# A change to a kernel

A Trainium2 kernel in raw Bass. Each change is traced through the code before it is run; then its result is given, and at the end why.

## The inputs

From the reference program:

~~~python
D_MODEL = 1024
BATCH = 1
SEQ = 256
DEPTH = 2
GRID_W = 64
CTX_LEN = 256
N_HEADS = 16
QK_NOPE = 64
QK_ROPE = 32
ROPE_FREQS = QK_ROPE // 4
V_HEAD = 64
Q_LORA = 256
KV_LORA = 128
ROPE_THETA = 10000.0
ATTN_DIM = N_HEADS * V_HEAD
SM_SCALE = (QK_NOPE + QK_ROPE) ** -0.5
Q_BLOCK = 128
F_GROUPS = 4
F_GROUP_DIM = 128
FOURIER_DIM = F_GROUPS * F_GROUP_DIM
OFF_KV = Q_LORA
OFF_KR = OFF_KV + KV_LORA
OFF_F = OFF_KR + QK_ROPE
OFF_G = OFF_F + FOURIER_DIM
IN_COLS = OFF_G + 2 * D_MODEL
D_FF = 2816
N_EXPERTS = 8
TOP_K = 2
D_FF_EXPERT = 3584
N_DENSE = (DEPTH + 1) // 2
N_MOE = DEPTH // 2
ALPHA = (2 * DEPTH) ** 0.25
BETA = (8 * DEPTH) ** -0.25
LN_EPS = 1e-6
RMS_EPS = 1e-6
kernel_name = "hybrid_mla_fnet_moe_diffusion_block"
_drawn_inputs = setup_inputs
def setup_inputs(seed: int = 0) -> dict:
    key = jax.random.key(seed)
    ks = jax.random.split(key, 32)
    def nrm(k, shape, scale):
        return jax.random.normal(k, shape, jnp.float32) * scale
    D = D_MODEL
    return {
        "x": nrm(ks[0], (BATCH, SEQ, D), 1.0),
        "c": nrm(ks[1], (BATCH, D), 1.0),
        "ctx": nrm(ks[2], (BATCH, CTX_LEN, D), 1.0),
        "c_ctx": nrm(ks[3], (D,), 1.0),
        "w_mod": nrm(ks[4], (DEPTH, D, 6 * D), 0.5 * D ** -0.5),
        "b_mod": nrm(ks[5], (DEPTH, 6 * D), 0.02),
        "w_in": nrm(ks[6], (DEPTH, D, IN_COLS), D ** -0.5),
        "g_q": 1.0 + nrm(ks[7], (DEPTH, Q_LORA), 0.02),
        "w_uq": nrm(ks[8], (DEPTH, Q_LORA, N_HEADS * (QK_NOPE + QK_ROPE)), Q_LORA ** -0.5),
        "g_kv": 1.0 + nrm(ks[9], (DEPTH, KV_LORA), 0.02),
        "w_uk": nrm(ks[10], (DEPTH, KV_LORA, N_HEADS * QK_NOPE), KV_LORA ** -0.5),
        "w_uv": nrm(ks[11], (DEPTH, KV_LORA, N_HEADS * V_HEAD), BETA * KV_LORA ** -0.5),
        "w_ao": nrm(ks[12], (DEPTH, ATTN_DIM, D), ATTN_DIM ** -0.5),
        "w_fo": nrm(ks[13], (DEPTH, FOURIER_DIM, D), BETA * FOURIER_DIM ** -0.5),
        "w_out": nrm(ks[14], (DEPTH, D, D), BETA * D ** -0.5),
        "ln1_g": 1.0 + nrm(ks[15], (DEPTH, D), 0.02),
        "ln1_b": nrm(ks[16], (DEPTH, D), 0.02),
        "ln2_g": 1.0 + nrm(ks[17], (DEPTH, D), 0.02),
        "ln2_b": nrm(ks[18], (DEPTH, D), 0.02),
        "w_ff_gate": nrm(ks[19], (N_DENSE, D, D_FF), D ** -0.5),
        "w_ff_up": nrm(ks[20], (N_DENSE, D, D_FF), BETA * D ** -0.5),
        "w_ff_down": nrm(ks[21], (N_DENSE, D_FF, D), BETA * D_FF ** -0.5),
        "w_router": nrm(ks[22], (N_MOE, D, N_EXPERTS), D ** -0.5),
        "b_router": nrm(ks[23], (N_MOE, N_EXPERTS), 0.01),
        "w_e_gate": nrm(ks[24], (N_MOE, N_EXPERTS, D, D_FF_EXPERT), D ** -0.5),
        "w_e_up": nrm(ks[25], (N_MOE, N_EXPERTS, D, D_FF_EXPERT), BETA * D ** -0.5),
        "w_e_down": nrm(ks[26], (N_MOE, N_EXPERTS, D_FF_EXPERT, D), BETA * D_FF_EXPERT ** -0.5),
    }
def setup_inputs(seed=0):
    import zlib
    import numpy as np
    out = dict(_drawn_inputs(seed))
    spreads = {}
    factors = {'ctx': 8.0,
     'c_ctx': 8.0,
     'b_mod': 8.0,
     'g_q': 8.0,
     'w_uq': 8.0,
     'g_kv': 8.0,
     'w_uk': 8.0,
     'w_uv': 6.343,
     'w_ao': 6.248,
     'b_router': 57.254}
    for name, (base, spread) in spreads.items():
        noise = np.random.default_rng([zlib.crc32(name.encode()), seed]).standard_normal(out[name].shape)
        drawn = base * np.exp(spread * noise) if base else spread * noise
        out[name] = __import__('jax').numpy.asarray(drawn.astype(out[name].dtype))
    for name, factor in factors.items():
        out[name] = (out[name] * factor).astype(out[name].dtype)
    return out
~~~

## The kernel

This version passes the check below. Parts that the changes do not touch are left out, as marked.

~~~python
from contextlib import ExitStack
import numpy as np
import concourse.bass as bass
from concourse import mybir
ALU = mybir.AluOpType
ACT = mybir.ActivationFunctionType
AX = mybir.AxisListType
F32 = mybir.dt.float32
F32R = mybir.dt.float32r
I32 = mybir.dt.int32
U32 = mybir.dt.uint32
P = 128
D = 1024
KD = D // P
# ... lines 15 to 18 left out
DEPTH = 2
HEADS = 16
NOPE = 64
ROPE = 32
QK = NOPE + ROPE
VH = 64
# ... lines 25 to 31 left out
OFF_G = OFF_F + FG * FC
# ... lines 33 to 35 left out
D_FE = 3584
# ... lines 37 to 44 left out
NFC = D_FE // 512
JOB_CHUNKS = 6 * NFC
E_SLOTS = SLOTS + 2
assert JOB_CHUNKS % E_SLOTS == 0 and JOB_CHUNKS % HIS == 0
LIGHT = {"h": P // 2, "q": P // 4}
HALVES = {c: P // m for c, m in LIGHT.items()}
SECOND = P // 2
HEAVY = P + SECOND
# ... lines 53 to 65 left out
S_GQ = S_C + 2 * KD
S_GKV = S_GQ + 2 * DEPTH
# ... lines 68 to 95 left out
BLOCKS = {True: block_order("hhqhqhqhqhhqqq"), False: block_order("q" * NFC)}
def expert_plan(two):
    after = [[] for _ in range(JOB_CHUNKS)]
    amid = [[] for _ in range(JOB_CHUNKS)]
    def put(t, *steps):
        after[t].extend(steps)
    def light(c, b, gate, up, down):
        put(gate, ("lgate", c, b))
        put(up, ("lup", c, b))
        amid[down].append(("lturn", c, b))
        put(down, ("ldown", c, b))
# ... lines 107 to 114 stand in the diff
    put(8, ("turn_sel",))
    put(9, ("turn_lsel", first))
    if two:
        put(10, ("turn_lsel", "q"))
    for i, (c, b) in enumerate(BLOCKS[two]):
        if two:
            at = 3 * i + (i < NFC)
            light(c, b, at, at + 1, at + 2)
        else:
            light(c, b, 6 * b + 1, 6 * b + 2, 6 * b + 4)
    if two:
        put(33, ("spread", "h", 0))
        amid[34].append(("spread", "h", 1))
        put(34, ("spread", "h", 2))
        amid[35].append(("spread", "h", 3))
    for fc in range(NFC):
        up = CHUNK_OF[("up", fc, 0)]
        put(up, ("sig", fc))
        if two:
            put(up + 1, ("sig2", fc))
        put(up + 2, ("act", fc))
    for fc in range(NFC):
        t = 6 * fc + 5 if fc < NFC - 1 else JOB_CHUNKS - 4
        put(t, ("turn", fc))
# ... lines 139 to 145 stand in the diff
        plan.append(("second", t))
        if t and ("low", t - 1) not in plan:
            plan.append(("low", t - 1))
        plan += amid[t]
        plan.append(("high", t))
        plan += after[t]
    return plan + [("low", JOB_CHUNKS - 1)]
def body_chunks(plan):
    chunks, freed = [], []
    for step in plan:
# ... lines 156 to 159 left out
        elif step[0] in ("lgate", "lup", "ldown"):
# ... lines 161 to 174 left out
def ring_chunks(w):
# ... lines 176 to 184 left out
    for l in range(DEPTH):
# ... lines 186 to 199 left out
        for u, (kind, jj) in enumerate(MERGE):
            src, k, c0 = {"ga": (w_in, KD, OFF_G), "gf": (w_in, KD, OFF_G + D), "ao": (w["w_ao"][l], KD, 0),
# ... lines 202 to 227 left out
def merged_plan(l):
# ... lines 229 to 238 left out
    for i in range(len(tiles) + 4):
# ... lines 240 to 249 left out
        g, at = divmod(i, per_group)
# ... lines 251 to 255 left out
def build(nc, w, out):
    ctx = ExitStack()
    with ctx:
        def sem(name):
            return ctx.enter_context(nc.semaphore(name))
# ... lines 261 to 276 left out
        reg_a = ctx.enter_context(nc.sbuf_tensor("reg_a", [P, 4096], F32))
# ... lines 278 to 280 left out
        lat_kv = ctx.enter_context(nc.sbuf_tensor("lat_kv", [P, NTOK], F32))
        at_lat = nc.sbuf_base - 4 * NTOK
        lat_q = ctx.enter_context(nc.sbuf_tensor("lat_q", [P, 2, NTOK], F32))
# ... lines 284 to 287 left out
        gate1 = ctx.enter_context(nc.sbuf_tensor("gate1", [P, 2, D], F32))
        gate2 = ctx.enter_context(nc.sbuf_tensor("gate2", [P, 2, D], F32))
        c_act = ctx.enter_context(nc.sbuf_tensor("c_act", [P, KD, 32], F32))
        modcol = ctx.enter_context(nc.sbuf_tensor("modcol", [P, DEPTH, 4, KD, 2], F32))
# ... lines 292 to 298 left out
        psum = ctx.enter_context(nc.psum_tensor("psum", [P, 8, 512], F32))
# ... lines 300 to 325 left out
        xn = reg_a[:, 2048:4096].rearrange("p (b n) -> p b n", b=2)
# ... lines 327 to 360 left out
        xg_mod = gate1[:, :, 0:512]
# ... lines 362 to 372 left out
        xn_of = [xn, reg_q[:, 10240:12288].rearrange("p (b n) -> p b n", b=2), xn_2, xn]
        at = [0]
        def part(n):
            at[0] += n
            return reg_q[:, at[0] - n:at[0]]
        e_sig, e_tmp, e_a = part(512), part(512), part(512)
        e_sig2, e_tmp2, e_a2 = part(256), part(256), part(256)
        l_sig, l_tmp, l_a = part(256), part(256), part(256)
        a2_t = part(4 * P).rearrange("p (b i n) -> p b i n", b=2, i=2)
        la_t = part(2 * P).rearrange("p (i n) -> p i n", i=2)
        x2 = part(KD * SECOND).rearrange("p (k n) -> p k n", k=KD)
# ... lines 384 to 391 stand in the diff
        at[0] = 8192
        gate_l = {"h": part(512), "q": part(256)}
        route_c = part(R_END)
# ... lines 395 to 401 left out
        rt = part(1460)
# ... lines 403 to 436 left out
        def job_counts(eng):
            eng.wait_ge(route_ready, 1)
            twos = eng.value_load(n_jobs_i[0:1, 0:1], min_val=1, max_val=3)
            ones = eng.value_load(n_jobs_i[0:1, 1:2], min_val=1, max_val=8)
            return twos, ones, eng.snap(twos + ones)
        def slot_at(at, top=NSLOT - 1):
            return nc.s_assert_within(at, 0, top, skip_runtime_bounds_check_because=
                                      "the loops' counts add up to fewer than NSLOT slots")
        def in_body(eng, two, g, twos):
            if two:
                return g * BODY[True], g * TURNS[True]
            return (eng.snap(g * BODY[False] + twos * (BODY[True] - BODY[False])),
# ... lines 449 to 454 stand in the diff
        slot_free = sem("slot_free")
        hi_ok = sem("hi_ok")
        lo_dve, lo_pool = sem("lo_dve"), sem("lo_pool")
# ... lines 458 to 496 left out
        fg_mm, fu_mm, fg_sig, fa_done = sem("fg_mm"), sem("fu_mm"), sem("fg_sig"), sem("fa_done")
        fd_mm = sem("fd_mm")
        r_mm, r_taken, route_ready = sem("r_mm"), sem("r_taken"), sem("route_ready")
# ... lines 500 to 506 stand in the diff
        at_mm, at_ok, at_lo_ok = sem("at_mm"), sem("at_ok"), sem("at_lo_ok")
        turn2_mm, a2t_ok = sem("turn2_mm"), sem("a2t_ok")
        st_mm, st_ok = sem("st_mm"), sem("st_ok")
        x_scaled, y_gated = sem("x_scaled"), sem("y_gated")
        y_zero, yhi_ok, y_dve, y2_ok = sem("y_zero"), sem("yhi_ok"), sem("y_dve"), sem("y2_ok")
# ... lines 512 to 518 stand in the diff
        l_st_mm, l_st_ok = of_light("l_st_mm"), of_light("l_st_ok")
        l_sc_mm, l_sc_ok = of_light("l_sc_mm"), of_light("l_sc_ok")
        chunks = ring_chunks(w)
        n_static = len(chunks)
        index_of = {name: n for n, (name, _) in enumerate(chunks)}
        arrive = []
        per_slot = [0] * max(RING.values())
        for n, (_, dmas) in enumerate(chunks):
            per_slot[n % SLOTS] += 16 * len(dmas)
            arrive.append(per_slot[n % SLOTS])
        is_split = [name[0] in SPLIT for name, _ in chunks]
# ... lines 530 to 566 left out
        def _(sp):
# ... lines 568 to 576 left out
            def load(n):
# ... lines 578 to 582 left out
                for c0, shape, src in chunks[n][1]:
                    sp.dma_start(slot_view(n, c0, shape), src).then_inc(landed[n % SLOTS], 16)
# ... lines 585 to 599 left out
            def pair_body(two, g, twos, total):
                base, _ = in_body(sp, two, g, twos)
                at = {"e": g, **{c: slot_at(light_at(two, c, g, twos, total)) for c in (("h", "q") if two else ("q",))}}
# ... lines 603 to 620 left out
            twos, ones, total = job_counts(sp)
# ... lines 622 to 630 left out
        def _(pe):
            pending = []
            def mm(o, lhs, rhs, start, stop, sig=None, free=None, **kw):
                ins = pe.matmul(o, lhs, rhs, start=start, stop=stop, **kw)
                if free is not None:
                    pending.append(free)
                if sig is not None:
                    ins.then_inc(sig, 1)
                elif pending:
                    ins.then_inc(pending.pop(0), 1)
                return ins
# ... lines 642 to 690 left out
            def turn_first(t):
# ... lines 692 to 695 left out
                for half in range(2):
# ... lines 697 to 699 left out
                    ins.then_inc(xn_turned[half], 1)
            def turn_tiles(use):
                _, _, tiles = ln_uses[use]
                for i, t in enumerate(tiles):
                    n = tiles_before[use] + i
                    pe.wait_ge(xn_ready, n + 1)
                    for half in range(2):
# ... lines 707 to 712 left out
                        ins.then_inc(xn_turned[half], 1)
# ... lines 714 to 775 left out
            def attention(l):
# ... lines 777 to 780 left out
                def fill(g, i):
# ... lines 782 to 796 left out
                    elif i in (1, 2):
                        c0 = 4 * ROPE + (i - 1) * P
# ... lines 799 to 801 left out
                    elif i in (3, 5):
                        c0 = 0 if i == 3 else P
# ... lines 804 to 813 left out
                def score(c):
                    u, g, h, _, s, qt = tiles[c]
# ... lines 816 to 834 left out
                def pv(u):
# ... lines 836 to 840 left out
                    for k in range(nt):
                        for h in range(2):
                            c0 = (2 * pair + h) * VH
# ... lines 844 to 855 left out
            def merge(l):
# ... lines 857 to 859 left out
                for u, (kind, jj) in enumerate(MERGE):
# ... lines 861 to 866 left out
                    for i in range(2):
# ... lines 868 to 872 left out
                        for k in range(kn):
# ... lines 874 to 877 left out
                            elif kind == "ao":
                                part = (k >= 4) + (k >= 7)
# ... lines 880 to 890 left out
            def output_projection(l):
                pe.wait_ge(mod_done, mod_at[(l, 11)] + 1)
                for dh in range(2):
                    for kk in range(2):
# ... lines 895 to 898 left out
                        for i, t in enumerate(range(t0[l], TT)):
                            cols = slice(t * P, (t + 1) * P)
# ... lines 901 to 906 left out
            def dense_mixer():
# ... lines 908 to 924 left out
                for dh in range(2):
                    for i, (fg, n) in enumerate(DOWN):
# ... lines 927 to 933 left out
                        for f, t in order:
                            pe.wait_ge(as_hi, dh * FT + f + 1)
                            pe.wait_ge(as_lo, dh * FT + f + 1)
                            cols = slice(t * P, (t + 1) * P)
# ... lines 938 to 941 left out
            def router():
# ... lines 943 to 949 left out
                mm(psum[:, 2, 0:NE], tri, taken[:, 0, :], start=True, stop=True)
                mm(psum[:, 3, 0:NE], one.to_broadcast([P, P]), taken[:, 0, :], start=True, stop=False)
                mm(psum[:, 3, 0:NE], tri, taken[:, 1, :], start=False, stop=True)
# ... lines 953 to 970 stand in the diff
                rows = slice(dh * SECOND, (dh + 1) * SECOND)
                mm(psum[:, bank, :], sel_slot[:, t, :], y_hi[:, cols], start=True, stop=False)
                mm(psum[:, bank, :], sel_slot[:, t, :], y_lo[:, cols], start=False, stop=not two,
# ... lines 974 to 976 left out
            def spread(c, n, banks):
                t, dh = divmod(n, 2)
                m = LIGHT[c]
                for i, bank in enumerate(banks):
                    at = len(banks) * dh + i
# ... lines 982 to 984 left out
            def pair_body(two, g, twos, total):
                base, turns = in_body(pe, two, g, twos)
                j42, j7 = g * JOB_CHUNKS, g * NFC
# ... lines 988 to 995 left out
                def second(t):
                    kind, fc, h = JOB_ORDER[t]
                    slot = arrived_at("e", t)
                    if kind == "gate" and h == 0:
# ... lines 1000 to 1006 stand in the diff
                        pe.wait_ge(a2t_ok, j7 + (fc + 1))
                        v = e_slot[slot].rearrange("p (f n) -> p f n", f=2)
                        for f in range(2):
                            side, i = divmod(2 * h + f, 2)
                            for dh in range(2):
                                end = f == 1 and dh == 1
                                mm(psum[dh * SECOND:(dh + 1) * SECOND, 6, :],
                                   a2_t[:, fc % 2, i, side * SECOND:(side + 1) * SECOND],
                                   v[:, f, dh * 512:(dh + 1) * 512], start=(fc == 0 and h == 0 and f == 0),
                                   stop=(fc == NFC - 1 and h == 1 and f == 1), sig=second_mm if end else None,
# ... lines 1017 to 1019 left out
                    c0 = 0 if kind == "gate" else 256
# ... lines 1021 to 1038 left out
                def high(t):
                    kind, fc, h = JOB_ORDER[t]
                    if h == 0:
                        if kind == "down":
                            pe.wait_ge(at_ok, j7 + (fc + 1))
                            pe.wait_ge(at_lo_ok, j7 + (fc + 1))
# ... lines 1045 to 1047 left out
                        elif fc:
                            pe.wait_ge(e_tmp_ok if kind == "gate" else a_ok, j7 + fc)
# ... lines 1050 to 1067 left out
                def light(c, kind, b):
                    m = LIGHT[c]
                    tiles = HALVES[c]
                    wide = 512 // tiles
                    for h in range(2):
                        slot = arrived_at(c, CHUNK_OF[(kind, b, h)])
                        if kind == "down":
                            v = e_slot[slot].rearrange("p (f n) -> p f n", f=2)
                            per = wide // P
                            cols = D // tiles
# ... lines 1078 to 1085 left out
                        else:
                            v = e_slot[slot].rearrange("p (k n) -> p k n", k=4)
                            c0 = 0 if kind == "gate" else wide
                            for k in range(4):
                                for i in range(tiles):
                                    end = k == 3 and i == tiles - 1
                                    mm(psum[i * m:(i + 1) * m, 7, c0:c0 + wide], x_l[c][:, 4 * h + k, :],
                                       v[:, k, i * wide:(i + 1) * wide], start=(h == 0 and k == 0),
                                       stop=(h == 1 and k == 3), sig=w_used if end else None, skip_group_check=True)
                first = "h" if two else "q"
                for step in PLANS[two]:
# ... lines 1097 to 1099 left out
                            second(step[1])
                    elif op == "low":
                        low_part(step[1])
# ... lines 1103 to 1117 stand in the diff
                            pe.wait_ge(l_add_ok["q"], j7 + 1)
                            pe.wait_ge(l_st_ok["q"], g + 1)
                            pe.wait_ge(sc_ok, g * 4 + 3)
                        elif c == "q":
                            pe.wait_ge(l_sc_ok["q"], g * 4 + n)
                        elif n == 0:
                            pe.wait_ge(a2t_ok, j7 + 5)
                            pe.wait_ge(l_add_ok["h"], j7 + NFC)
# ... lines 1126 to 1145 left out
                    elif op == "turn_lsel":
# ... lines 1147 to 1149 left out
                        else:
                            pe.wait_ge(l_st_ok[first], g + 1)
                        for t in range(2):
                            ins = pe.transpose(psum[:, 3, t * P:(t + 1) * P], sel_tok_l[c][:, t, :], ident)
                        ins.then_inc(l_st_mm[c], 1)
                    elif op == "lgate":
                        _, c, b = step
                        i = BLOCKS[two].index((c, b))
                        if i:
                            c0, b0 = BLOCKS[two][i - 1]
                            pe.wait_ge(l_add_ok[c0], j7 + (b0 + 1 + (c0 == "q")))
                        else:
                            pe.wait_ge(l_add_ok["q"], j7 + 1)
                        if b == 0:
                            pe.wait_ge(l_x_ok[c], g + 1)
                        light(c, "gate", b)
                    elif op == "lup":
                        _, c, b = step
                        light(c, "up", b)
                    elif op == "lturn":
                        _, c, b = step
                        pe.wait_ge(l_a_ok[c], j7 + (b + 1))
# ... lines 1172 to 1174 left out
                    elif op == "ldown":
                        _, c, b = step
                        pe.wait_ge(l_at_ok[c], j7 + (b + 1))
                        light(c, "down", b)
                    elif op == "turn":
                        fc = step[1]
                        if fc == 0:
                            pe.wait_ge(l_x_ok["q"], g + 1)
# ... lines 1183 to 1186 left out
                        pe.wait_ge(a_ok, j7 + (fc + 1))
# ... lines 1188 to 1190 left out
                    elif op == "turn2":
                        fc = step[1]
                        pe.wait_ge(at_ok, j7 + (fc + 1))
                        pe.wait_ge(at_lo_ok, j7 + (fc + 1))
                        pe.wait_ge(a2_ok, j7 + (fc + 1))
                        for i in range(2):
                            ins = pe.transpose(psum[:, 3, i * P:(i + 1) * P], e_a2[:, i * P:(i + 1) * P], ident)
# ... lines 1198 to 1203 stand in the diff
            pe.wait_ge(c_ready, 1)
            turn_first(0)
            turn_first(1)
# ... lines 1207 to 1219 left out
                if l == 0:
                    dense_mixer()
                    turn_tiles(2)
# ... lines 1223 to 1231 stand in the diff
                pair_body(False, pe.snap(i + twos), twos, total)
# ... lines 1233 to 1239 stand in the diff
                    pe.wait_ge(y_dve, 2 * total + n + 1)
                scatter(n, (6, 7, 4, 5)[n], False)
                if n >= 2:
# ... lines 1243 to 1245 left out
        def _(act):
# ... lines 1247 to 1314 left out
            def modulate_first(half):
                act.wait_ge(mod_done, 2 * half + 2)
# ... lines 1317 to 1336 left out
            for l in range(DEPTH):
                a = q0[l]
                for i in range(3):
                    act.wait_ge(in_mm, 8 * l + i + 1)
                    if i < 2:
                        dst, gcol, c0 = lat_q[:, i, a:NTOK], S_GQ + 2 * l + i, a
                    else:
                        dst, gcol, c0 = lat_kv[:, :], S_GKV + l, 0
                    act.activation(dst, psum[:, i, c0:NTOK], ACT.Copy, scale=small[:, gcol:gcol + 1])
                    act.activation(squares[:, i, c0:NTOK], psum[:, i, c0:NTOK], ACT.Square).then_inc(in_act, 1)
# ... lines 1347 to 1394 left out
                def turned(c):
                    u, g, _, h, s, qt = tiles[c]
# ... lines 1397 to 1478 left out
            for c in LIGHT:
                m, wide = LIGHT[c], D // HALVES[c]
                for i in range(HALVES[c]):
                    ins = act.activation(gate_l[c][i * m:(i + 1) * m, :],
                                         gate2[i * m:(i + 1) * m, 1, i * wide:(i + 1) * wide], ACT.Copy)
# ... lines 1484 to 1499 stand in the diff
                act.activation(xg_hi[:, 0:4, :].rearrange("p k n -> p (k n)"), xg_mod[:, 0, :], ACT.Copy)\
                   .then_inc(xg_act, 1)
            def outputs_hi(i):
# ... lines 1503 to 1505 left out
            def pair_body(two, g):
                base, turns = in_body(act, two, g, twos)
                j42, j7 = g * JOB_CHUNKS, g * NFC
# ... lines 1509 to 1516 left out
                for step in PLANS[two]:
# ... lines 1518 to 1521 left out
                    elif op == "sig":
                        fc = step[1]
                        act.wait_ge(w_used, used(two, base, "e", "gate", fc))
                        if fc:
                            act.wait_ge(a_ok, j7 + fc)
                        act.activation(e_sig, psum[:, 0, :], ACT.Sigmoid).then_inc(e_sig_ok, 1)
                    elif op == "sig2":
                        fc = step[1]
                        act.wait_ge(second_mm, j42 + (CHUNK_OF[("up", fc, 1)] + 1))
                        if fc:
                            act.wait_ge(a2_ok, j7 + fc)
                        act.activation(e_sig2, psum[:, 2, 0:256], ACT.Sigmoid).then_inc(s2_ok, 1)
                    elif op == "turn":
                        fc = step[1]
                        act.wait_ge(at_mm, j7 + (fc + 1))
                        act.activation(at_hi[:, fc % 2, :, :].rearrange("p f n -> p (f n)"), psum[:, 3, :], ACT.Copy)\
                           .then_inc(at_ok, 1)
                    elif op == "turn2":
                        fc = step[1]
                        act.wait_ge(turn2_mm, j7 + (fc + 1))
                        act.activation(a2_t[:, fc % 2, :, :].rearrange("p i n -> p (i n)"), psum[:, 3, 0:2 * P], ACT.Copy)\
                           .then_inc(a2t_ok, 1)
                    elif op == "lup":
                        _, c, b = step
                        wide = 512 // HALVES[c]
                        act.wait_ge(w_used, used(two, base, c, "up", b))
                        act.activation(l_sig[:, 0:wide], psum[:, 7, 0:wide], ACT.Sigmoid).then_inc(l_sig_ok[c], 1)
                    elif op == "lturn":
                        _, c, b = step
                        n = 512 // HALVES[c] // P
                        act.wait_ge(l_turn_mm[c], j7 + (b + 1))
# ... lines 1553 to 1565 left out
        def _(dve):
# ... lines 1567 to 1571 left out
            def mod_take(b):
# ... lines 1573 to 1575 left out
                if cb in GATE_BLOCKS:
                    gate = gate1 if cb < 6 else gate2
                    c0 = (cb % 2) * 512
                    dve.tensor_copy(gate[:, 0, c0:c0 + 512], psum[:, 5, :])
                    dve.tensor_copy(gate[:, 1, c0:c0 + 512], psum[:, 6, :]).then_inc(mod_done, 1)
                else:
# ... lines 1582 to 1585 left out
                    dve.scalar_tensor_tensor(out=dst, in0=src, scalar=float(m % 2), in1=bias, op0=ALU.add,
                                             op1=ALU.add).then_inc(mod_done, 1)
# ... lines 1588 to 1603 left out
            def modulate(l, which, t, n):
                dve.wait_ge(xn_turned[1], n + 1)
                s, m = t // 2, 2 * (which - 1)
                if (l, which) == (0, 2):
                    cols = slice(t * P, (t + 1) * P)
# ... lines 1609 to 1617 left out
            def norm_b(use, t, n):
                _, _, tiles = ln_uses[use]
# ... lines 1620 to 1624 left out
            def residual(t, dh, y, gate):
                cols = slice(dh * 512, (dh + 1) * 512)
# ... lines 1627 to 1654 left out
            def modulate_first(half):
                dve.wait_ge(mod_done, 2 * half + 2)
# ... lines 1657 to 1675 left out
            for l in range(DEPTH):
# ... lines 1677 to 1691 left out
                dve.tensor_tensor(k_rope[64:96, :], rope_a[64:96, :], rope_b[64:96, :], ALU.add).then_inc(kr_sum, 1)
# ... lines 1693 to 1828 left out
            dve.memset(y_l["q"], 0.0).then_inc(l_add_ok["q"], 1)
# ... lines 1830 to 1834 left out
            dve.wait_ge(l_add_ok["q"], 1)
# ... lines 1836 to 1855 left out
            dve.tensor_tensor(taken[:, :, :], hot[:, :, 0, :], hot[:, :, 1, :], ALU.add).then_inc(r_taken, 1)
# ... lines 1857 to 1890 left out
            link(dve.tensor_scalar(place_j[:, :, NE:NJOB], place_j[:, :, 0:NE], -float(HEAVY), 0.0, ALU.add, ALU.max))
            for t in range(2):
                to_slots(job_at[:, 0, t, :], place_j[:, t, :])
            dve.tensor_scalar(job_at[:, 1, :, :], job_at[:, 0, :, :], -float(P + 1), None, ALU.add)
            link(dve.tensor_scalar(job_at[:, 0, :, :], job_at[:, 0, :, :], -1.0, None, ALU.add))
            twos, ones, total = job_counts(dve)
            def select(two, i):
                at = bass.ds(slot_at(i), 1)
                for t in range(2):
                    ins = dve.tensor_scalar(sel_tok[:, t, :], iota, job_at[:, 0, t, at], None, ALU.is_equal)
                if two:
# ... lines 1902 to 1914 stand in the diff
                dve.tensor_copy(hi[1], xg_mod[:, 1, :]).then_inc(xd_ok, 1)
                dve.wait_ge(xd_ok, i * 2 + 2)
                low(lo[1], xg_mod[:, 1, :], hi[1])
                dve.wait_ge(xg_act, i + 1)
                low(lo[0], xg_mod[:, 0, :], hi[0]).then_inc(xg_dve, 1)
            def weigh(n, src, at, done):
# ... lines 1921 to 1924 left out
                dve.scalar_tensor_tensor(out=acc, in0=src,
                                         scalar=job_w[:, t, bass.ds(slot_at(at, NSLOT), 1)],
                                         in1=acc, op0=ALU.mult, op1=ALU.add).then_inc(done, 1)
            def outputs_lo(base, i):
# ... lines 1929 to 1932 left out
                for dh in range(2):
                    dve.wait_ge(yhi_ok, 2 * i + (dh + 1))
                    cols = slice(dh * 512, (dh + 1) * 512)
                    low(y_lo[:, cols], psum[:, 4 + dh, :], y_hi[:, cols]).then_inc(y_dve, 1)
            def pair_body(two, g, i=None):
                base, _ = in_body(dve, two, g, twos)
                j42, j7 = g * JOB_CHUNKS, g * NFC
# ... lines 1940 to 1946 left out
                def light_select(c):
                    at = bass.ds(slot_at(light_at(two, c, g, twos, total)), 1)
                    for t in range(2):
                        ins = dve.tensor_scalar(sel_tok_l[c][:, t, :], iota_l[c], job_at[:, 0, t, at], None, ALU.is_equal)
                    ins.then_inc(l_sel[c], 1)
# ... lines 1952 to 1955 left out
                dve.tensor_tensor(y2, psum[:, 6, :], gate_l["h"], ALU.mult).then_inc(y2_ok, 1)
                for step in PLANS[two]:
                    op = step[0]
# ... lines 1959 to 1971 stand in the diff
                            dve.wait_ge(sc_ok, g * 4 + (n + 1))
                        dve.wait_ge(l_sc_mm[c], g * 4 + (n + 1))
                        weigh(n, psum[:, 5:7, 0:256] if c == "q" else psum[:, 3, :],
                              light_at(two, c, g, twos, total) + (c == "h"), l_sc_ok[c])
# ... lines 1976 to 1995 left out
                    elif op == "sig":
                        fc = step[1]
                        dve.wait_ge(e_sig_ok, j7 + (fc + 1))
                        dve.tensor_tensor(e_tmp, e_sig, psum[:, 0, :], ALU.mult).then_inc(e_tmp_ok, 1)
                    elif op == "sig2":
                        fc = step[1]
                        dve.wait_ge(s2_ok, j7 + (fc + 1))
                        dve.tensor_tensor(e_tmp2, e_sig2, psum[:, 2, 0:256], ALU.mult).then_inc(t2_ok, 1)
                        dve.wait_ge(t2_ok, j7 + (fc + 1))
                        if fc:
                            dve.wait_ge(turn2_mm, j7 + fc)
                        dve.tensor_tensor(e_a2, e_tmp2, psum[:, 2, 256:512], ALU.mult).then_inc(a2_ok, 1)
                    elif op == "act":
                        fc = step[1]
                        dve.wait_ge(e_tmp_ok, j7 + (fc + 1))
                        dve.wait_ge(w_used, used(two, base, "e", "up", fc))
                        if fc:
                            dve.wait_ge(at_mm, j7 + fc)
                        dve.tensor_tensor(e_a, e_tmp, psum[:, 1, :], ALU.mult).then_inc(a_ok, 1)
                    elif op == "turn":
                        fc = step[1]
                        dve.wait_ge(at_ok, j7 + (fc + 1))
                        low(at_lo[:, fc % 2, :, :].rearrange("p f n -> p (f n)"), psum[:, 3, :],
                            at_hi[:, fc % 2, :, :].rearrange("p f n -> p (f n)")).then_inc(at_lo_ok, 1)
                    elif op == "lup":
                        _, c, b = step
                        wide = 512 // HALVES[c]
                        dve.wait_ge(l_sig_ok[c], j7 + (b + 1))
                        dve.tensor_tensor(l_tmp[:, 0:wide], l_sig[:, 0:wide], psum[:, 7, 0:wide], ALU.mult)\
                            .then_inc(l_tmp_ok[c], 1)
                        dve.wait_ge(l_tmp_ok[c], j7 + (b + 1))
                        dve.tensor_tensor(l_a[:, 0:wide], l_tmp[:, 0:wide], psum[:, 7, wide:2 * wide], ALU.mult)\
                            .then_inc(l_a_ok[c], 1)
                    elif op == "ldown":
                        _, c, b = step
                        cols = D // HALVES[c]
                        dve.wait_ge(w_used, used(two, base, c, "down", b))
                        if b == 0:
                            ins = dve.tensor_copy(y_l[c], psum[:, 7, 0:cols])
                        else:
                            ins = dve.tensor_tensor(y_l[c], y_l[c], psum[:, 7, 0:cols], ALU.add)
                        if b == NFC - 1:
                            ins.then_inc(l_sum_ok[c], 1)
                            dve.wait_ge(l_sum_ok[c], g + 1)
# ... lines 2040 to 2050 stand in the diff
            with dve.Fori(0, ones) as i:
                pair_body(False, dve.snap(i + twos), i)
            outputs_lo(twos * JOB_CHUNKS + total * BODY[False], total)
            dve.wait_ge(ln_in, 32 * 4)
            for n in range(4):
# ... lines 2056 to 2059 left out
                at = 2 if n % 2 == 0 else 0
# ... lines 2061 to 2075 left out
                dve.scalar_tensor_tensor(out=src, in0=z_sb[:, t, :], scalar=ln_rstd[:, k % 4:k % 4 + 1],
                                         in1=ln_last[1], op0=ALU.mult, op1=ALU.add).then_inc(x_new, 1)
        @block.gpsimd
        def _(pool):
# ... lines 2080 to 2086 left out
            def weights_of(use, t, i):
# ... lines 2088 to 2094 left out
                pool.tensor_tensor(x_res[:, t, :], z_of[use][:, t % 2, :], ln_rows[:, 1, :], ALU.add).then_inc(x_new, 1)
            for l in range(DEPTH):
# ... lines 2097 to 2119 left out
                for u, (kind, jj) in enumerate(MERGE):
                    if kind == "fo":
                        pool.wait_ge(g_mul, 16 * l + 8 + 2 * jj + 2)
                        for m in (2 * jj, 2 * jj + 1):
                            pool.tensor_tensor(merged[:, m, a:NTOK], gates[:, m, a:NTOK], gates[:, KD + m, a:NTOK],
                                               ALU.add).then_inc(m_done, 1)
# ... lines 2126 to 2139 left out
            twos, ones, total = job_counts(pool)
            def lows(two, g):
                for t in range(JOB_CHUNKS):
                    slot = RING_AT[two][("e", t)] % RING[two]
                    pool.wait_ge(hi_ok, g * JOB_CHUNKS + (n_split + t + 1))
                    if two:
                        pool.wait_ge(second_mm, g * JOB_CHUNKS + (t + 1))
# ... lines 2147 to 2153 left out
def constants():
# ... lines 2155 to 2162 left out
    both = np.stack([np.cos(ang), -np.sin(ang)], 1) / np.sqrt(SEQ)
# ... lines 2164 to 2172 left out
    for m in range(P):
        first = m // nf % 2 == 0
# ... lines 2175 to 2189 left out
    both = np.stack([c_ctx, c[0]], -1).reshape(KD, P, 2).transpose(1, 0, 2).reshape(P, -1)
# ... lines 2191 to 2227 left out
~~~

## The check

Each version is built for the chip and then run in the instruction-level simulator with its race detector on. The run must end, and the outputs must be finite and agree with the reference within bounds. A version can fail by a data race, a semaphore race, a deadlock, NaN or inf, wrong values, a read of memory that it has not written, or a refusal by the build. The simulator fills memory that was never written with NaN and refuses most reads of bytes that still belong to an earlier tile.

## Change 1, to the kernel above

~~~diff
--- before.py
+++ after.py
@@ -107,8 +107,6 @@
     first = "h" if two else "q"
     put(0, ("gather", first))
     put(1, ("scatter", 0), ("scatter", 1), ("scatter", 2))
-    if two:
-        put(2, ("gather", "q"))
     put(3, ("scatter", 3))
     for n in range(4):
         put(n + 4 if two else 2 + n // 2, ("spread", "q", n))
@@ -139,7 +137,10 @@
         if two:
             put(t + 1, ("turn2", fc))
     put(30, ("select",))
-    put(JOB_CHUNKS - 3, ("next",))
+    if two:
+        amid[JOB_CHUNKS - 2].append(("next",))
+    else:
+        put(JOB_CHUNKS - 3, ("next",))
     put(JOB_CHUNKS - 2, ("taken",))
     plan = []
     for t in range(JOB_CHUNKS):
@@ -384,8 +385,9 @@
         y2 = part(512)
         y_l = {"h": part(512), "q": part(256)}
         x_l = {c: part(KD * m).rearrange("p (k n) -> p k n", k=KD) for c, m in LIGHT.items()}
-        sel_tok, sel_tok2 = (part(2 * P).rearrange("p (t n) -> p t n", t=2) for _ in range(2))
-        sel_tok_l = {c: part(2 * P).rearrange("p (t n) -> p t n", t=2) for c in LIGHT}
+        sel_heavy, sel_light = (part(4 * P).rearrange("p (t n) -> p t n", t=2) for _ in range(2))
+        sel_tok, sel_tok2 = sel_heavy[:, :, 0:P], sel_heavy[:, :, P:2 * P]
+        sel_tok_l = {"h": sel_light[:, :, 0:P], "q": sel_light[:, :, P:2 * P]}
         sel_slot2 = part(2 * P).rearrange("p (t n) -> p t n", t=2)
         sel_slot_l = {c: part(2 * P).rearrange("p (t n) -> p t n", t=2) for c in LIGHT}
         assert at[0] <= 8192
@@ -449,6 +451,16 @@
                     eng.snap(g * TURNS[False] + twos * (TURNS[True] - TURNS[False])))
         def used(two, base, c, kind, fc):
             return base + (n_split + FREED_AT[two][(c, CHUNK_OF[(kind, fc, 1)])] + 1)
+        def heavy_at(two, k, c0, n):
+            per, wide = (2, HEAVY) if two else (4, P)
+            at = k % per * wide + c0
+            return psum[:, k // per, at:at + n]
+        def few_at(two, k, c0, n):
+            if not two:
+                at = k * LIGHT["q"] + c0
+                return psum[:, 3, at:at + n]
+            at = k % 5 * (LIGHT["h"] + LIGHT["q"]) + c0
+            return psum[:, 3 if k < 5 else 7, at:at + n]
         def light_at(two, c, g, twos, total):
             return total + g if c == "h" else total + twos + g
         landed = [sem(f"landed{i}") for i in range(max(RING.values()))]
@@ -500,7 +512,7 @@
         r_diff, r_exp = sem("r_diff"), sem("r_exp")
         sel_ready = sem("sel_ready")
         xg_mm, xm_ok, xd_ok, xg_act, xg_dve = (sem(n) for n in ("xg_mm", "xm_ok", "xd_ok", "xg_act", "xg_dve"))
-        x2_mm, x2_ok = sem("x2_mm"), sem("x2_ok")
+        x2_act, x2_dve = sem("x2_act"), sem("x2_dve")
         second_mm, hi_used = sem("second_mm"), sem("hi_used")
         e_sig_ok, e_tmp_ok, a_ok = sem("e_sig_ok"), sem("e_tmp_ok"), sem("a_ok")
         s2_ok, t2_ok, a2_ok = sem("s2_ok"), sem("t2_ok"), sem("a2_ok")
@@ -512,7 +524,7 @@
         sc_mm, sc_ok = sem("sc_mm"), sem("sc_ok")
         def of_light(name):
             return {c: sem(f"{name}_{c}") for c in LIGHT}
-        l_sel, l_gather_mm, l_x_ok = of_light("l_sel"), of_light("l_gather_mm"), of_light("l_x_ok")
+        l_sel, l_gather_mm, l_x_ok = of_light("l_sel"), sem("l_gather_mm"), of_light("l_x_ok")
         l_sig_ok, l_tmp_ok, l_a_ok = of_light("l_sig_ok"), of_light("l_tmp_ok"), of_light("l_a_ok")
         l_turn_mm, l_at_ok = of_light("l_turn_mm"), of_light("l_at_ok")
         l_add_ok, l_sum_ok = of_light("l_add_ok"), of_light("l_sum_ok")
@@ -953,18 +965,11 @@
                 mm(psum[:, 4, 0:NE], one.to_broadcast([P, P]), taken[:, 0, :], start=True, stop=False)
                 mm(psum[:, 4, 0:NE], one.to_broadcast([P, P]), taken[:, 1, :], start=False, stop=True, sig=r_mm)
             def gather(two):
-                if two:
-                    for k in range(KD):
-                        for t in range(2):
-                            mm(psum[:, 2, k * SECOND:(k + 1) * SECOND], xn[:, t, k * P:(k + 1) * P],
-                               sel_tok2[:, t, 0:SECOND], start=(t == 0), stop=(t == 1),
-                               sig=x2_mm if k == KD - 1 and t == 1 else None)
-                for half in range(2):
-                    for k in range(4):
-                        d0 = (4 * half + k) * P
-                        for t in range(2):
-                            mm(psum[:, half, k * P:(k + 1) * P], xn[:, t, d0:d0 + P], sel_tok[:, t, :],
-                               start=(t == 0), stop=(t == 1), sig=xg_mm if half == 1 and k == 3 and t == 1 else None)
+                for k in range(KD):
+                    for t in range(2):
+                        mm(heavy_at(two, k, 0, HEAVY if two else P), xn[:, t, k * P:(k + 1) * P],
+                           sel_heavy[:, t, 0:HEAVY if two else P], start=(t == 0), stop=(t == 1),
+                           sig=xg_mm if k == KD - 1 and t == 1 else None)
             def scatter(n, bank, two):
                 t, dh = divmod(n, 2)
                 cols = slice(dh * 512, (dh + 1) * 512)
@@ -1000,7 +1005,8 @@
                         if fc:
                             pe.wait_ge(a2_ok, j7 + fc)
                         else:
-                            pe.wait_ge(x2_ok, g + 1)
+                            pe.wait_ge(x2_act, g + 1)
+                            pe.wait_ge(x2_dve, g + 1)
                     if kind == "down":
                         if fc == 0 and h == 0:
                             pe.wait_ge(l_sc_ok["q"], g * 4 + 4)
@@ -1103,15 +1109,16 @@
                     elif op == "high":
                         high(step[1])
                     elif op == "gather":
-                        c = step[1]
-                        m = LIGHT[c]
-                        pe.wait_ge(l_sel[c], g + 1)
-                        if c != first:
-                            pe.wait_ge(l_x_ok[first], g + 1)
+                        pe.wait_ge(l_sel["q"], g + 1)
+                        if two:
+                            pe.wait_ge(l_sel["h"], g + 1)
+                            pe.wait_ge(l_add_ok["q"], j7 + 1)
+                        n = LIGHT["q"] + (LIGHT["h"] if two else 0)
+                        c0 = P - LIGHT["h"] if two else P
                         for k in range(KD):
                             for t in range(2):
-                                mm(psum[:, 3, k * m:(k + 1) * m], xn[:, t, k * P:(k + 1) * P], sel_tok_l[c][:, t, 0:m],
-                                   start=(t == 0), stop=(t == 1), sig=l_gather_mm[c] if k == KD - 1 and t == 1 else None)
+                                mm(few_at(two, k, 0, n), xn[:, t, k * P:(k + 1) * P], sel_light[:, t, c0:c0 + n],
+                                   start=(t == 0), stop=(t == 1), sig=l_gather_mm if k == KD - 1 and t == 1 else None)
                     elif op == "spread":
                         _, c, n = step
                         if c == "q" and n == 0:
@@ -1198,6 +1205,8 @@
                         ins.then_inc(turn2_mm, 1)
                     elif op == "next":
                         pe.wait_ge(sel_ready, g + 2)
+                        if two:
+                            pe.wait_ge(a2t_ok, j7 + NFC)
                         gather(two)
                 assert not pending
             pe.wait_ge(const_in, 16)
@@ -1223,9 +1232,9 @@
             router()
             twos, ones, total = job_counts(pe)
             pe.wait_ge(sel_ready, 1)
-            gather(True)
             for i in range(HIS):
                 mm(psum[:, 3, 0:NE], ident, ident[:, 0:NE], start=True, stop=True, sig=hi_used)
+            gather(True)
             with pe.Fori(0, twos) as g:
                 pair_body(True, g, twos, total)
             with pe.Fori(0, ones) as i:
@@ -1233,7 +1242,8 @@
             pe.wait_ge(st_ok, total + 1)
             pe.wait_ge(l_add_ok["q"], total * NFC + 1)
             pe.wait_ge(l_st_ok["q"], total + 1)
-            pe.wait_ge(x2_ok, twos + 1)
+            pe.wait_ge(x2_act, twos + 1)
+            pe.wait_ge(x2_dve, twos + 1)
             pe.wait_ge(y_zero, ones + 1)
             for n in range(4):
                 if n < 2:
@@ -1484,16 +1494,14 @@
             ins.then_inc(x_scaled, 1)
             twos, ones, total = job_counts(act)
             def gathered(two, i):
+                act.wait_ge(xg_mm, i + 1)
                 if two:
-                    act.wait_ge(x2_mm, i + 1)
-                    for k in range(KD):
-                        ins = act.activation(x2[:, k, :], psum[:, 2, k * SECOND:(k + 1) * SECOND], ACT.Identity,
+                    for k in range(4):
+                        ins = act.activation(x2[:, k, :], heavy_at(two, k, P, SECOND), ACT.Identity,
                                              bias=modcol[:, 1, 2, k, 1:2], scale=modcol[:, 1, 3, k, 1:2])
-                    ins.then_inc(x2_ok, 1)
-                act.wait_ge(xg_mm, i + 1)
+                    ins.then_inc(x2_act, 1)
                 for k in range(4):
-                    cols = slice(k * P, (k + 1) * P)
-                    ins = act.activation(xg_mod[:, 0, cols], psum[:, 0, cols], ACT.Identity,
+                    ins = act.activation(xg_mod[:, 0, k * P:(k + 1) * P], heavy_at(two, k, 0, P), ACT.Identity,
                                          bias=modcol[:, 1, 2, k, 1:2], scale=modcol[:, 1, 3, k, 1:2])
                 ins.then_inc(xm_ok, 1)
                 act.wait_ge(xm_ok, i + 1)
@@ -1902,13 +1910,17 @@
                     for t in range(2):
                         ins = dve.tensor_scalar(sel_tok2[:, t, :], iota_l["h"], job_at[:, 1, t, at], None, ALU.is_equal)
                 ins.then_inc(sel_ready, 1)
-            def gathered(i):
+            def gathered(two, i):
                 dve.wait_ge(xg_mm, i + 1)
-                for k in range(4):
-                    cols = slice(k * P, (k + 1) * P)
-                    ins = dve.tensor_scalar(xg_mod[:, 1, cols], psum[:, 1, cols], modcol[:, 1, 3, 4 + k, 1:2],
-                                            modcol[:, 1, 2, 4 + k, 1:2], ALU.mult, ALU.add)
+                for k in range(4, KD):
+                    ins = dve.tensor_scalar(xg_mod[:, 1, (k - 4) * P:(k - 3) * P], heavy_at(two, k, 0, P),
+                                            modcol[:, 1, 3, k, 1:2], modcol[:, 1, 2, k, 1:2], ALU.mult, ALU.add)
                 ins.then_inc(xd_ok, 1)
+                if two:
+                    for k in range(4, KD):
+                        ins = dve.tensor_scalar(x2[:, k, :], heavy_at(two, k, P, SECOND), modcol[:, 1, 3, k, 1:2],
+                                                modcol[:, 1, 2, k, 1:2], ALU.mult, ALU.add)
+                    ins.then_inc(x2_dve, 1)
                 dve.wait_ge(xd_ok, i * 2 + 1)
                 hi = [xg_hi[:, 4 * h:4 * h + 4, :].rearrange("p k n -> p (k n)") for h in range(2)]
                 lo = [xg_lo[:, 4 * h:4 * h + 4, :].rearrange("p k n -> p (k n)") for h in range(2)]
@@ -1959,13 +1971,13 @@
                     if op == "high":
                         split_lo_of(step[1])
                     elif op == "gather":
-                        c = step[1]
-                        m = LIGHT[c]
-                        dve.wait_ge(l_gather_mm[c], g + 1)
-                        for k in range(KD):
-                            ins = dve.tensor_scalar(x_l[c][:, k, :], psum[:, 3, k * m:(k + 1) * m], modcol[:, 1, 3, k, 1:2],
-                                                    modcol[:, 1, 2, k, 1:2], ALU.mult, ALU.add)
-                        ins.then_inc(l_x_ok[c], 1)
+                        dve.wait_ge(l_gather_mm, g + 1)
+                        for c in ("h", "q") if two else ("q",):
+                            for k in range(KD):
+                                ins = dve.tensor_scalar(x_l[c][:, k, :],
+                                                        few_at(two, k, LIGHT["h"] if two and c == "q" else 0, LIGHT[c]),
+                                                        modcol[:, 1, 3, k, 1:2], modcol[:, 1, 2, k, 1:2], ALU.mult, ALU.add)
+                            ins.then_inc(l_x_ok[c], 1)
                     elif op == "spread":
                         _, c, n = step
                         if c == "q":
@@ -2040,11 +2052,11 @@
                             ins = dve.tensor_tensor(y_l[c], y_l[c], gate_l[c], ALU.mult)
                         ins.then_inc(l_add_ok[c], 1)
                     elif op == "taken":
-                        gathered(g + 1)
+                        gathered(two, g + 1)
             select(True, 0)
             for t in range(2):
                 to_slots(job_w[:, t, 1:NSLOT + 1], comb_j[:, t, :])
-            gathered(0)
+            gathered(True, 0)
             dve.wait_ge(x_scaled, 2)
             with dve.Fori(0, twos) as g:
                 pair_body(True, g)
~~~

### Trace

1. Hunks in order.
   - Plan: `("gather","q")` at chunk 2 is dropped. In a two body `("next",)` moves from after chunk 39 to the middle of chunk 40.
   - Buffers: `sel_tok`/`sel_tok2` become halves of `sel_heavy`, and `sel_tok_l` halves of `sel_light`.
   - New PSUM views `heavy_at` and `few_at`.
   - Semaphores: `x2_mm`/`x2_ok` become `x2_act`/`x2_dve`; `l_gather_mm` becomes a single semaphore.
   - PE `gather(two)` is merged over banks 0..3; the chunk-0 first gate waits on both x2 semaphores.
   - PE light gather is merged over banks 3 and 7, with new waits.
   - `next` gains an `a2t_ok` wait; the first gather moves behind the `hi_used` matmuls; the tail waits are renamed.
   - ACT `gathered` scales x2 for k 0..3; DVE `gathered` scales k 4..7.
   - DVE light gather writes `x_l` for h, then for q.

2. Space and views. Old: four selectors of 2*128 = 256 columns, 1024 in all. New: two of 512, 1024 in all. The assert `at[0] <= 8192` sees the same total. `heavy_at`, two: wide 192, columns 0 or 192, so bank k//2 in 0..3 ends at 384. One body: 128 each, banks 0 and 1. `few_at`, two: 96 per k, k 0..4 in bank 3 (ends 480), k 5..7 in bank 7 (ends 288). One body: 32 per k in bank 3. No output crosses a bank, which the Trainium skill's PSUM page requires.

3. Are the selector columns right? `sel_light[:, t, 64:160]` takes h columns 64..127, then q columns 0..31, where the old code took h columns 0..63. `iota_l` is left out. However, `sel_tok2` uses `iota_l["h"]`, and `scatter` takes rows `dh * SECOND` of its transpose for both halves, so the pattern must repeat every 64. Columns 64..127 then equal 0..63. The one body takes 128..159, q only. The heavy read 0..191 is `sel_tok` plus the first 64 of `sel_tok2`, the same columns as before.

4. Several groups share a bank with `start=True`. Each k finishes its t=0, t=1 pair before the next k starts. A later start clears the bank's bits but not its data, so finished columns survive.

5. Heavy gather at `next`, chunk 40: are banks 0..3 drained? `turn` 6 waited `a_ok` j7+7; DVE's `e_a` follows `e_tmp`, which follows ACT's sigmoid, so banks 0 and 1 are read. `turn2` 6 waited `a2_ok` j7+7, covering bank 2, and `at_ok`/`at_lo_ok`, covering bank 3's turn. Its own copy is covered by `a2t_ok` j7+7. All seven increments come earlier in the plan (`turn2` 6 follows chunk 39), so the wait ends.

6. Does `lturn` of the last light block destroy bank 3? Block 13 has at = 39, so `lturn` stands amid 41, after `next`. Its output bank is left out; the visible wait is only `l_a_ok`. No printed line puts it in bank 3, so nothing follows.

7. x2 counts. ACT and DVE increment at i=0 and once per two body, making twos+1. Chunk 0 of body g waits g+1 on both, and the tail waits twos+1. DVE k 4..7 and ACT k 0..3 write disjoint parts of x2. At reuse, the writes follow `xg_mm`, which follows PE's last x2 reads. The second-bank wait also covers DVE's reads of bank 2.

8. First gather. The HIS identity matmuls write bank 3, then the gather overwrites it on the same queue; readers wait `xg_mm`. The router's banks were read before `sel_ready`.

9. Light gather, body g, step 0. Bank 3 must be free of DVE's heavy reads (k 6, 7): `l_sel` g+1 comes from DVE behind `gathered`. Bank 7 must be free of the last light down: `l_add_ok["q"]` j7+1 stands for all seven q sums of each earlier body, and the last block is q. The writes are ordered. The `light_select` calls are left out; this change does not alter them.

10. Light gather, readers. DVE waits `l_gather_mm`, then runs eight h operations, the last with `then_inc(l_x_ok["h"])`, then eight q operations ending in `l_x_ok["q"]`. The q operations for k = 5, 6, 7 read bank 7 at columns 64..95, 160..191 and 256..287. Who writes bank 7 next? `BLOCKS[True][0]` is ("h", 0), at = 3*0+1 = 1, so `lgate` stands after chunk 1, behind scatters 0..2. It waits `l_add_ok["q"]` j7+1, already met in step 9, and for b == 0 `l_x_ok["h"]` g+1. It then writes `psum[i*m:(i+1)*m, 7, 0:256]`.

11. Does anything on PE between the two cover the q reads?
    - `l_x_ok["q"]` is awaited only by `turn` 0 (chunk 5) and, as b == 0, by the first q `lgate`, block 2 at chunk 7. Both come later.
    - The dropped gather at chunk 2 used bank 3 only, so bank 7 needed no such wait before.
    - `low(0)` needs the low part of chunk 0, which DVE issues at step `high(0)`, before its gather step. `low(1)` stands at chunk 2, after `lgate`.
    - `second(1)` and `high(1)` show no wait on DVE work behind the gather.
    - Scatters 0..2: their PE waits are left out. A wait on this body's `sc_ok` would cover it, since DVE weighs scatters after the q operations. The printed lines suggest three separate banks: three scatters are placed together, scatter 3 comes two chunks later, and `spread q` first waits `sc_ok` g*4+3. Their inputs (`y_dve`, `y2_ok`) come before the DVE steps.

    So `l_x_ok["h"]` releases PE while DVE may still read bank 7. Columns 64..95 and 160..191 are exactly overwritten; the whole bank is shared anyway. The Trainium skill's PSUM page states that a TensorE write beside a VectorE read in one bank and quadrant is a collision.

12. Bank 3 after the light gather has no such gap on the printed lines: `turn` 0 waits `l_x_ok["q"]`.

13. Weighing. Heavy gather, counts, views and selectors hold. The open place is bank 7 between DVE's q scaling and PE's first h `lgate`, in the very first two body. The printed lines leave it unordered, whatever the timing. Only an unseen scatter wait could close it. The forecast is a data race on PSUM bank 7.

Verdict before the run: it fails with a data race (chance of passing: 24 in 100).

### Result

The version failed with a data race.

~~~text
PsumBankConflict: PSUM bank conflict (core 0): PE WRITE(psum) and the earlier DVE READ(psum) both use PSUM bank 7, partitions 0-31, and nothing orders them: the earlier instruction is DVE instruction #988 and engine PE is only synchronized with DVE instructions through #980.
Prior Instruction I-16778 : DVE TensorScalarPtr out=[dt.float32@reg_q_set+6368:[[12288, 128], [1, 32]]] in=[dt.float32@psum_set+3840:[[4096, 128], [1, 32]], dt.float32@modcol_set+127:[[128, 128], [1, 1]], dt.float32@modcol_set+111:[[128, 128], [1, 1]]] op0=AluOpType.mult reverse0=False op1=AluOpType.add reverse1=False apply_transpose=False is_tensor_scalar_addr=False is_scalar_tensor_tensor=False is_tensor_tensor_scan=False negate_second_output=False  update:S[l_x_ok_q]++1
Current Instruction I-8533 :  PE Matmult wait:S[landed2]>=R[PE_tmp_8530] out=[dt.float32@psum_set+3584:[[4096, 64], [1, 256]]] in=[dt.float32@e_ring_50_set+4096:[[12288, 128], [1, 256]], dt.float32@reg_q_set+5632:[[12288, 128], [1, 64]]] start_tensor_calc=True stop_tensor_calc=False tile_size=(128, 64) tile_position=(0, 0) 
~~~

## Trying a fix

Step 11 found this. DVE #988 is the last q scaling, k = 7: psum+3840 is bank 7, column 256, and it updates `l_x_ok_q`. The PE Matmult at psum+3584 is the first h `lgate`; `l_x_ok["h"]` only synchronizes PE through #980.

~~~diff
--- before.py
+++ after.py
@@ -1168,4 +1168,5 @@
                         else:
                             pe.wait_ge(l_add_ok["q"], j7 + 1)
+                            pe.wait_ge(l_x_ok["q"], g + 1)
                         if b == 0:
                             pe.wait_ge(l_x_ok[c], g + 1)
~~~

The first `lgate` of each body now also waits for DVE's last q scaling, so all reads of bank 7 precede its write. In its gather step DVE waits only for `l_gather_mm`, sent earlier, and it goes from `l_x_ok["h"]`, which this `lgate` already awaited, to that increment with no further wait, so no cycle arises; the count g + 1 matches one increment per body. In a one body the wait is redundant. The remaining risk is a hidden second fault: `lturn` of block 13 would break the next gather if its left-out bank were 3, though bank 7 is likely. Chance of passing: 84 in 100.

The patched version passed the check.

The pass confirms that the one added wait closes the reported conflict and that no second fault stops this check; the patched version was not run on a chip. It cures the fault. It gives up the overlap of DVE's q scaling with PE's first h gate; in a one body the wait repeats the `b == 0` one. The forecast's "bank 7 is likely" for `lturn` rests on left-out lines, and the pass does not name that bank.

## Why change 1 failed

By the message and the Trainium skill's PSUM page, accesses by two engines to one bank and quadrant must be ordered, even on disjoint columns. Before the change both light gathers stayed in bank 3, and the second waited `l_x_ok[first]`; bank 7 needed no such wait. On a chip (not run), an actual overlap would raise `PSUM_COLLISION` and could corrupt the read, by the same page; whether the two overlap depends on timing.

The trace in hindsight. The forecast was right. Steps 10 and 11 decided it, and both hold: step 10 followed the q reads into the bank that the first h gate writes, and step 11 found no printed PE wait between them.

Step 11 rested on a guess about the left-out scatter waits ("suggest three separate banks"). The message settles that doubt: no wait before the gate, a scatter's included, had synchronized PE with DVE's q reads. Step 3 inferred the pattern of `iota_l`, and step 6 left the bank of `lturn` open, because those lines are left out. The patched version's pass shows that neither makes this check fail.

To carry over. When a change puts data into a PSUM bank that another matmul writes later, check that this matmul is ordered, by its own wait or through a chain of waits, after every other engine's reads of that bank and quadrant, not only after the reads that produce its own operand.
